# A change to a kernel

A Trainium2 kernel in raw Bass. Each change is traced through the code before it is run; then its result is given, and at the end why.

## The inputs

From the reference program:

~~~python
D_MODEL = 1024
BATCH = 1
SEQ = 256
DEPTH = 2
CHUNK = 64
POOL_WIDTH = D_MODEL // 4
POOL_WINDOWS = (2, 4, 8, 16)
POOL_GROUPS = len(POOL_WINDOWS)
POOL_GROUP_DIM = POOL_WIDTH // POOL_GROUPS
CONV_WIDTH = D_MODEL // 4
CONV_KERNEL = 31
ATTN_HEADS = 8
HEAD_DIM = 64
ATTN_WIDTH = ATTN_HEADS * HEAD_DIM
N_BRANCH = 3
Q_BLOCK = 128
D_FF = 2816
N_EXPERTS = 8
TOP_K = 2
D_FF_EXPERT = 3584
EPS = 1e-6
N_DENSE = (DEPTH + 1) // 2
N_MOE = DEPTH // 2
OFF_POOL = 0
OFF_CONV = OFF_POOL + POOL_WIDTH
OFF_Q = OFF_CONV + 2 * CONV_WIDTH
OFF_K = OFF_Q + ATTN_WIDTH
OFF_V = OFF_K + ATTN_WIDTH
OFF_F = OFF_V + ATTN_WIDTH
OFF_G = OFF_F + ATTN_HEADS
IN_COLS = OFF_G + N_BRANCH * D_MODEL
kernel_name = "hybrid_pool_conv_fox_moe_trunk"
_drawn_inputs = setup_inputs
def setup_inputs(seed: int = 0) -> dict:
    key = jax.random.key(seed)
    ks = jax.random.split(key, 32)
    L, D = DEPTH, D_MODEL
    nrm = lambda k, shape, fan_in: jax.random.normal(k, shape, jnp.float32) * (fan_in ** -0.5)
    gain = lambda k, shape: 1.0 + 0.05 * jax.random.normal(k, shape, jnp.float32)
    small = lambda k, shape: 0.02 * jax.random.normal(k, shape, jnp.float32)
    return {
        "x": jax.random.normal(ks[0], (BATCH, SEQ, D), jnp.float32),
        "g_mix": gain(ks[1], (L, D)),
        "w_in": nrm(ks[2], (L, D, IN_COLS), D),
        "b_gate": small(ks[3], (L, N_BRANCH * D)),
        "b_forget": jax.random.uniform(ks[4], (L, ATTN_HEADS), jnp.float32, 1.0, 6.0),
        "pool_w": nrm(ks[5], (L, POOL_GROUPS, POOL_GROUP_DIM, POOL_GROUP_DIM), POOL_GROUP_DIM),
        "pool_scale": gain(ks[6], (L, POOL_WIDTH)),
        "conv_w": nrm(ks[7], (L, CONV_KERNEL, CONV_WIDTH), CONV_KERNEL),
        "conv_b": small(ks[8], (L, CONV_WIDTH)),
        "conv_ln_g": gain(ks[9], (L, CONV_WIDTH)),
        "conv_ln_b": small(ks[10], (L, CONV_WIDTH)),
        "q_norm_g": gain(ks[11], (L, HEAD_DIM)),
        "k_norm_g": gain(ks[12], (L, HEAD_DIM)),
        "w_br_pool": nrm(ks[13], (L, POOL_WIDTH, D), POOL_WIDTH),
        "w_br_conv": nrm(ks[14], (L, CONV_WIDTH, D), CONV_WIDTH),
        "w_br_attn": nrm(ks[15], (L, ATTN_WIDTH, D), ATTN_WIDTH),
        "w_out": nrm(ks[16], (L, D, D), D),
        "g_ffn": gain(ks[17], (L, D)),
        "ffn_w1": nrm(ks[18], (N_DENSE, D, D_FF), D),
        "ffn_w3": nrm(ks[19], (N_DENSE, D, D_FF), D),
        "ffn_w2": nrm(ks[20], (N_DENSE, D_FF, D), D_FF),
        "router_w": nrm(ks[21], (N_MOE, D, N_EXPERTS), D),
        "exp_w1": nrm(ks[22], (N_MOE, N_EXPERTS, D, D_FF_EXPERT), D),
        "exp_w3": nrm(ks[23], (N_MOE, N_EXPERTS, D, D_FF_EXPERT), D),
        "exp_w2": nrm(ks[24], (N_MOE, N_EXPERTS, D_FF_EXPERT, D), D_FF_EXPERT),
    }
def setup_inputs(seed=0):
    import zlib
    import numpy as np
    out = dict(_drawn_inputs(seed))
    spreads = {}
    factors = {'b_gate': 2.678, 'conv_ln_b': 2.748, 'k_norm_g': 3.007}
    for name, (base, spread) in spreads.items():
        noise = np.random.default_rng([zlib.crc32(name.encode()), seed]).standard_normal(out[name].shape)
        drawn = base * np.exp(spread * noise) if base else spread * noise
        out[name] = __import__('jax').numpy.asarray(drawn.astype(out[name].dtype))
    for name, factor in factors.items():
        out[name] = (out[name] * factor).astype(out[name].dtype)
    return out
~~~

## The kernel

This version passes the check below. Parts that the changes do not touch are left out, as marked.

~~~python
from contextlib import ExitStack
import numpy as np
import concourse.bass as bass
from concourse import mybir
F32 = mybir.dt.float32
F32R = mybir.dt.float32r
I32 = mybir.dt.int32
U32 = mybir.dt.uint32
ALU = mybir.AluOpType
ACT = mybir.ActivationFunctionType
AX_X = mybir.AxisListType.X
P = 128
D = 1024
KC = D // P
S = 256
TT = S // P
DEPTH = 2
HEADS = 8
HD = 64
# ... lines 20 to 23 left out
OFF_POOL, OFF_CONV, OFF_Q, OFF_K, OFF_V, OFF_F, OFF_G = 0, 256, 768, 1280, 1792, 2304, 2312
# ... lines 25 to 39 left out
P_V, P_CONV, P_Q, P_K, P_POOL, P_GATE, P_BRPOOL, P_BRCONV, P_BRATTN, P_OUT = 0, 2, 4, 6, 8, 9, 21, 22, 23, 25
MIX_PIECES = 29
# ... lines 42 to 47 left out
DENSE0 = MIX_PIECES
MOE0 = BASE[1] + MIX_PIECES
UNITS = 37
# ... lines 51 to 61 stand in the diff
GROUPS = ((0, 0), (1, 0), (0, 1), (1, 1))
TURN_BANKS = (4, 7)
TAPS_AT = {6: 6, 7: 6, 8: 1, 9: 1, 10: 2, 11: 2, 12: 6, 13: 5, 14: 5, 15: 4, 16: 5, 17: 4}
TAPS_AHEAD = {12: 2, 13: 3, 14: 2, 15: 3, 16: 3, 17: 2}
# ... lines 66 to 79 left out
def trunk(nc, xt, consts, params, w_in, w_br_pool, w_br_conv, w_br_attn, w_out,
          ffn_w1, ffn_w3, ffn_w2, exp_w1, exp_w3, exp_w2, out):
    with ExitStack() as ctx:
# ... lines 83 to 86 left out
        bank = [ctx.enter_context(nc.psum_tensor(f"bank{i}", [P, 512], F32)) for i in range(8)]
# ... lines 88 to 91 left out
        xT = sb("xT", [P, KC, S])
# ... lines 93 to 95 left out
        hH = sb("h_high", [P, KC, S], F32R)
# ... lines 97 to 103 left out
        warm, root2, rtok = misc[:, 0:1], misc[:, 2:4], misc[:, 4:6]
# ... lines 105 to 130 left out
        xgf = gate[:, 0:8, :]
# ... lines 132 to 134 left out
        with ExitStack() as dense_:
# ... lines 136 to 142 left out
            zero = db("zero", [P, 512], F32R)
            sl = db("sl", [P, 512])
            gu = db("gu", [P, 512])
# ... lines 146 to 148 left out
        htH = sb("ht_high", [P, TT, D], F32R)
        htL = sb("ht_low", [P, TT, D], F32R)
# ... lines 151 to 165 left out
        wt = sb("wt", [P, 4, TT])
# ... lines 167 to 198 left out
        def unit_ready(eng, l, u):
            if UNIT_LAST[u]:
                eng.wait_ge(s["used"], BASE[l] + UNIT_PIECE[u] + 1)
            else:
                eng.wait_ge(s["unit_part"], PARTS * l + UNIT_LAST[:u + 1].count(False))
        def x_ready(eng, nn, m):
# ... lines 205 to 208 left out
            else:
                eng.wait_ge(s["unit_used_dve"], len(DVE_UNITS) * (nn // 2) + DVE_UNITS.index(33 + m) + 1)
        def load_piece(sp, c, r, src, k):
            if not (isinstance(r, int) and c < RING):
                sp.wait_ge(s["used"], num(c - RING + 1, r))
            sp.dma_start(fold(raw[c % RING][:], k), src).then_inc(raw_in[c % RING], 16)
        def split_high(act, c, r=0):
            act.wait_ge(raw_in[c % RING], 16 * (c // RING + 1) if isinstance(r, int) else r * 16 + 16 * (c // RING + 1))
# ... lines 217 to 224 left out
        def products(pe, dst, terms, start=True, stop=True):
            for i, (lh, ll, rh, rl) in enumerate(terms):
                pe.matmul(dst, lh, rh, start=start and i == 0, stop=False)
                pe.matmul(dst, lh, rl, start=False, stop=False)
                last = pe.matmul(dst, ll, rh, start=False, stop=stop and i == len(terms) - 1)
            return last
        block = ctx.enter_context(nc.Block())
        @block.sync
        def _(sp):
            sp.dma_start(par[:, 0, 0:A_POOLW], params[:, 0, 0:A_POOLW]).then_inc(s["gains_in"], 16)
            for m in range(2):
                sp.dma_start(xT[:, 2 * m:2 * m + 2, :], xt[:, 2 * m:2 * m + 2, :]).then_inc(x_in[m], 16)
            first = w_in[0].rearrange("(k p) n -> p k n", p=P)[:, :, OFF_V:OFF_V + 256]
            sp.dma_start(fold(raw[0][:], KC)[:, 0:4, :], first[:, 0:4, :]).then_inc(s["first_in"], 16)
            for m in range(2, 4):
                sp.dma_start(xT[:, 2 * m:2 * m + 2, :], xt[:, 2 * m:2 * m + 2, :]).then_inc(x_in[m], 16)
            sp.dma_start(fold(raw[0][:], KC)[:, 4:8, :], first[:, 4:8, :]).then_inc(raw_in[0], 16)
# ... lines 242 to 244 left out
            for l in range(DEPTH):
# ... lines 246 to 253 left out
                if l == 0:
                    load_piece(sp, DENSE0, 0, d1[:, :, 0:S], KC)
                    load_piece(sp, DENSE0 + 1, 0, d3[:, :, 0:S], KC)
                    def pair(i):
                        for u in range(2):
                            c = DENSE0 + 2 + 3 * u
                            at = bass.ds(i * (2 * S) + (u + 1) * S, S)
                            load_piece(sp, c, i, d1[:, :, at], KC)
                            load_piece(sp, c + 1, i, d3[:, :, at], KC)
                            load_piece(sp, c + 2, i, d2[bass.ds(i * 2 + u, 1)].rearrange("b p k n -> (b p) k n"), 2)
# ... lines 264 to 270 left out
            def job(j, e):
                one = bass.ds(e, 1)
                def up(c, w, kn, f0, n):
                    for k0 in range(0, KC, kn):
                        load_piece(sp, c, r0, w[one, :, k0:k0 + kn, f0:f0 + n].rearrange("e p k n -> (e p) k n"), kn)
                        c += 1
                    return c
# ... lines 278 to 300 left out
        def _(pool):
            for l in range(DEPTH):
# ... lines 303 to 306 left out
                for m in range(4):
                    pool.wait_ge(s["unit_used_dve"], len(DVE_UNITS) * l + DVE_UNITS.index(25 + m) + 1)
# ... lines 309 to 311 left out
            pool.wait_ge(s["unit_used_dve"], len(DVE_UNITS) + DVE_UNITS.index(33) + 1)
# ... lines 313 to 318 left out
        def _(act):
# ... lines 320 to 325 left out
            def x_scaled(nn, m):
# ... lines 327 to 338 left out
                ins.then_inc(s["xg_full"], 1)
# ... lines 340 to 343 left out
            def norm(nn, ahead=()):
                act.wait_ge(s["norm_stats"], nn + 1)
                nc.scalar.activation(rt[:, 0:S], bank[3][:, 0:S], ACT.Sqrt, bias=A(0, A_EPS),
                                     scale=1.0 / D).then_inc(s["norm_root"], 1)
# ... lines 348 to 353 left out
            def mixer(l):
# ... lines 355 to 377 left out
                for n in range(3, MIX_PIECES):
# ... lines 379 to 391 left out
                    if n == 6:
                        act.wait_ge(s["f_soft"], 2 * l + 1)
                        nc.scalar.activation(fg[:, 2, :], fg[:, 1, :], ACT.Exp, scale=-1.0).then_inc(s["act_step"], 1)
# ... lines 395 to 422 left out
                    if 7 <= n <= 10:
                        u = n - 3
                        unit_ready(act, l, u)
                        nc.scalar.activation(qsq[:, u % 2, :], bank[UNIT_BANK[u]][:], ACT.Square).then_inc(s["qk_sq"], 1)
# ... lines 427 to 441 left out
                    if 8 <= n <= 11:
                        u = n - 4
                        act.wait_ge(s["qk_stats"], 4 * l + u - P_Q + 1)
                        if u > P_Q:
                            act.wait_ge(s["unit_used_dve"], len(DVE_UNITS) * l + DVE_UNITS.index(u - 1) + 1)
# ... lines 447 to 450 left out
                    if n == 11:
                        unit_ready(act, l, P_POOL)
                        nc.scalar.activation(pt_, fold(bank[UNIT_BANK[P_POOL]][:], 2), ACT.Copy).then_inc(s["unit_used_act"], 1)
# ... lines 454 to 475 left out
            def dense():
                norm(1)
                def block_steps(par_, before, last=False, first=False):
                    if first:
                        act.wait_ge(s["d_scaled"], 2)
                        nc.scalar.activation(gu[:], sl[:], ACT.Silu).then_inc(s["d_silu"], 1)
                    else:
                        act.wait_ge(s["used"], before * 3 + (DENSE0 + 2) - last)
                        nc.scalar.activation(sl[:], bank[par_][:], ACT.Silu).then_inc(s["d_silu"], 1)
                    act.wait_ge(s["d_mult"], before + 1)
                    nc.scalar.activation(gH2 if last else gH[:], gu[:], ACT.Copy).then_inc(s["d_high"], 1)
                def pair(i, first=False):
                    for u in range(2):
                        c = DENSE0 + 2 + 3 * u
                        if not (first and u == 0):
                            split_high(act, c, i)
                            split_high(act, c + 1, i)
                        block_steps(u, i * 2 + u, first=first and u == 0)
                        split_high(act, c + 2, i)
                pair(0, first=True)
                with act.Fori(1, (DENSE_BLOCKS - 1) // 2) as i:
                    pair(i)
                split_high(act, DENSE0 + DENSE_PIECES - 1)
# ... lines 499 to 506 left out
            def experts():
                act.wait_ge(s["norm_stats"], 4)
                for t in range(TT):
                    ins = nc.scalar.activation(root2[:, t:t + 1], bank[(3, 6)[t]][:, 0:1], ACT.Sqrt, bias=A(0, A_EPS),
                                               scale=1.0 / D)
                ins.then_inc(s["norm_root"], 1)
                act.wait_ge(s["norm_step"], 4)
                for f, (t, half_) in enumerate(GROUPS):
# ... lines 515 to 526 stand in the diff
                    act.wait_ge(s["used"], j * JOB_PIECES + MOE0)
                    act.wait_ge(s["m_ptout"], j * 2 + 2)
                    for h in range(2):
                        nc.scalar.activation(ysH[:, 512 * h:512 * h + 512], bank[2 + h][:], ACT.Copy,
                                             scale=gslot[:]).then_inc(s["m_yhigh"], 1)
                def t_high(count, a):
                    act.wait_ge(s["m_t"], count)
                    nc.scalar.activation(geH[:, 512 * a:512 * a + 512], bank[TURN_BANKS[a]][:], ACT.Copy).then_inc(s["m_high"], 1)
# ... lines 535 to 544 stand in the diff
                        for k in range(3):
                            split_high(act, c + k, r0)
                        y_out(j)
# ... lines 548 to 550 left out
                    for i in range(WIDE):
# ... lines 552 to 557 left out
                        for k in range(2, 7):
                            split_high(act, c + k, r0)
                        for a in range(2 if i else 1):
# ... lines 561 to 566 stand in the diff
                    split_high(act, c, r0)
# ... lines 568 to 574 stand in the diff
                job(0)
                act.wait_ge(s["jobs_ready"], 1)
                njobs = act.value_load(jobi[0:1, 12:13], min_val=EXPERTS, max_val=EXPERTS + EXTRA_JOBS)
# ... lines 578 to 602 left out
        def _(dve):
            steps = [0]
            def step(ins):
                ins.then_inc(s["dve_step"], 1)
                steps[0] += 1
            def stepped():
                dve.wait_ge(s["dve_step"], steps[0])
# ... lines 610 to 612 left out
            def norm(nn):
                dve.wait_ge(s["norm_root"], nn + 1)
# ... lines 615 to 621 left out
                for k in range(KC):
                    if nn == 0 and k == 4:
                        small_low(0)
                    nc.vector.scalar_tensor_tensor(
                        out=hf[:, k, :], in0=xT[:, k, :], scalar=A(nn // 2, (A_GMIX, A_GFFN)[nn % 2] + k),
                        in1=rinv[:, 0:S], op0=ALU.mult, op1=ALU.mult).then_inc(s["norm_h"], 1)
# ... lines 628 to 637 left out
            def mixer(l):
# ... lines 639 to 666 left out
                def head_norm(h):
# ... lines 668 to 670 left out
                    for t, (a, z) in enumerate(((0, 128), (128, 384))):
                        nc.vector.tensor_scalar(prob[:, h % 2, a:z], prob[:, h % 2, a:z], pinv[:, h % 2, t:t + 1],
                                                None, ALU.mult).then_inc(s["prob_done"], 1)
                def branch(u):
# ... lines 675 to 682 left out
                    if br == 2:
                        dve.wait_ge(s["unit_used_dve"], len(DVE_UNITS) * l + DVE_UNITS.index(u) + 1)
                        dve.wait_ge(s["two_merged"], 4 * l + m + 1)
                        nc.vector.tensor_tensor(dst, dst, g, ALU.add).then_inc(s["merged"], 1)
                def residual(u):
# ... lines 688 to 695 left out
                    nc.vector.tensor_tensor(xT[:, 2 * m:2 * m + 2, :], xT[:, 2 * m:2 * m + 2, :],
                                            fold(bank[UNIT_BANK[u]][:], 2), ALU.add).then_inc(s["unit_used_dve"], 1)
# ... lines 698 to 707 left out
                for n in range(3, MIX_PIECES):
# ... lines 709 to 725 left out
                    if n == 20:
                        dve.wait_ge(s["ln_mean"], l + 1)
                        for c in range(CONVC):
                            nc.vector.scalar_tensor_tensor(out=cv[:, c, :], in0=bank[3][:, 0:S], scalar=-1.0 / 256,
                                                           in1=cv[:, c, :], op0=ALU.mult, op1=ALU.add).then_inc(s["ln_zc"], 1)
# ... lines 731 to 741 left out
                    if n == 23:
# ... lines 743 to 747 left out
                        nc.vector.tensor_scalar(yf[:], cs[:], 0.5, None, ALU.mult).then_inc(s["y_full"], 1)
# ... lines 749 to 769 left out
                    if n == 5:
                        dve.wait_ge(s["f_logits"], l + 1)
                        step(nc.vector.tensor_tensor(
                            fg[:, 0, :].rearrange("p (t h) -> p t h", t=TT), bank[3][:, 256:272].rearrange("p (t h) -> p t h", t=TT),
                            A(l, A_BF, 8).unsqueeze(1).to_broadcast([P, TT, HEADS]), ALU.add))
                        stepped()
                        nc.vector.scalar_tensor_tensor(out=fg[:, 1, :], in0=fg[:, 0, :], scalar=-1.0, in1=fg[:, 0, :],
                                                       op0=ALU.mult, op1=ALU.max).then_inc(s["f_soft"], 1)
                        nc.vector.tensor_scalar(fg[:, 4, :], fg[:, 0, :], 0.0, None, ALU.min).then_inc(s["f_soft"], 1)
                    split_low(dve, b + n)
                    if n == 6:
                        dve.wait_ge(s["unit_used_act"], len(ACT_UNITS) * l + ACT_UNITS.index(3) + 1)
                        step(nc.vector.tensor_scalar(cs[:], cs[:], 0.5, 0.5, ALU.mult, ALU.add))
                        stepped()
                        nc.vector.tensor_tensor(zp[:, :, PAD:], cs[:], fold(bank[UNIT_BANK[2]][:], 2),
                                                ALU.mult).then_inc(s["unit_used_dve"], 1)
                        dve.wait_ge(s["unit_used_dve"], len(DVE_UNITS) * l + 1)
                    if 8 <= n <= 11:
                        u = n - 4
                        dve.wait_ge(s["qk_root"], 4 * l + u - P_Q + 1)
                        step(nc.vector.reciprocal(rinv[:], rt[:]))
                        stepped()
                        nc.vector.scalar_tensor_tensor(
                            out=qk[:, 2 * (u - P_Q):2 * (u - P_Q) + 2, :], in0=fold(bank[UNIT_BANK[u]][:], 2),
                            scalar=A(l, A_QG if u < P_K else A_KG), in1=fold(rinv[:], 2),
                            op0=ALU.mult, op1=ALU.mult).then_inc(s["unit_used_dve"], 1)
                    if n == 9:
                        dve.wait_ge(s["act_step"], 2 * l + 2)
                        dve.wait_ge(s["nlf_zero"], l + 1)
                        for at in (0, 32):
                            nc.vector.tensor_tensor(nlf[:, :, at:at + 8], fg[:, 3, :].rearrange("p (t h) -> p t h", t=TT),
# ... lines 801 to 804 left out
                    if n == 12:
                        dve.wait_ge(s["bias_high"], l + 1)
                        nc.vector.tensor_tensor(crow[32:64, :], bank[6][32:64, 0:384], crow[32:64, :].bitcast(F32),
# ... lines 808 to 813 stand in the diff
                    x_scaled_low(2 * l + 1, m)
                    if m == 3:
# ... lines 816 to 838 stand in the diff
                    dve.wait_ge(s["d_high"], before + 1)
                    nc.vector.tensor_tensor(gL2 if last else gL[:], gu[:], (gH2 if last else gH[:]).bitcast(F32),
                                            ALU.subtract).then_inc(s["d_low"], 1)
                def pair(i, first=False):
                    for u in range(2):
                        c = DENSE0 + 2 + 3 * u
                        if not (first and u == 0):
                            split_low(dve, c, i)
                            split_low(dve, c + 1, i)
                        block_steps(u, i * 2 + u, first=first and u == 0)
                        split_low(dve, c + 2, i)
                pair(0, first=True)
                with dve.Fori(1, (DENSE_BLOCKS - 1) // 2) as i:
                    pair(i)
                split_low(dve, DENSE0 + DENSE_PIECES - 1)
                block_steps(0, DENSE_BLOCKS - 1, last=True)
                split_low(dve, BASE[1])
                for m in range(4):
                    if m < 3:
                        dve.wait_ge(s["d_y"], m + 1)
                    else:
                        dve.wait_ge(s["used"], BASE[1])
                    nc.vector.tensor_tensor(xT[:, 2 * m:2 * m + 2, :], xT[:, 2 * m:2 * m + 2, :], fold(bank[4 + m][:], 2),
# ... lines 862 to 868 left out
            def ht_low(f):
                t, half_ = GROUPS[f]
                cols = slice(512 * half_, 512 * half_ + 512)
                dve.wait_ge(s["ht_high"], f + 1)
                nc.vector.scalar_tensor_tensor(out=htL[:, t, cols], in0=bank[XG_BANKS[f]][:], scalar=rtok[:, t:t + 1],
                                               in1=htH[:, t, cols].bitcast(F32), op0=ALU.mult,
                                               op1=ALU.subtract).then_inc(s["ht_low"], 1)
            def route():
# ... lines 877 to 881 left out
                dve.wait_ge(s["norm_root"], 4)
                nc.vector.reciprocal(rtok, root2).then_inc(s["norm_step"], 1)
# ... lines 884 to 893 left out
                nc.vector.tensor_tensor(wt[:, 0, :], top[:, :, 1], top[:, :, 0], ALU.subtract).then_inc(s["r_lg"], 1)
# ... lines 895 to 912 left out
            def job_table():
                iota8 = C(C_IOTA)[:, 0:8]
                dve.wait_ge(s["r_exp"], 1)
                step(nc.vector.tensor_scalar(wt[:, 2, :], wt[:, 1, :], 1.0, None, ALU.add))
                stepped()
                step(nc.vector.reciprocal(wt[:, 3, :], wt[:, 2, :]))
                stepped()
                step(nc.vector.tensor_tensor(wt[:, 2, :], wt[:, 1, :], wt[:, 3, :], ALU.mult))
                stepped()
                for t in range(TT):
                    step(nc.vector.tensor_scalar(tmp8[:, t, :], pick[:, 1, t, :], wt[:, 2, t:t + 1], None, ALU.mult))
                stepped()
                for t in range(TT):
                    step(nc.vector.scalar_tensor_tensor(out=jobs[:, 2, t, 0:8], in0=pick[:, 0, t, :], scalar=wt[:, 3, t:t + 1],
                                                        in1=tmp8[:, t, :], op0=ALU.mult, op1=ALU.add))
                stepped()
                step(nc.vector.tensor_scalar(cnt[:, 1, :], cnt[:, 0, :], P + 0.5, None, ALU.is_gt))
                step(nc.vector.tensor_scalar(cnt[:, 4, :], iota8, -1.0, 16.0, ALU.mult, ALU.add))
                stepped()
                step(nc.vector.tensor_tensor(cnt[:, 2, :], cnt[:, 1, :], cnt[:, 4, :], ALU.mult))
                stepped()
                step(nc.vector.max(cnt[:, 3, :], cnt[:, 2, :]))
                step(nc.vector.tensor_reduce(cnt[:, 5, 0:1], cnt[:, 1, :], AX_X, ALU.add))
                stepped()
                for k in range(EXTRA_JOBS):
                    step(nc.vector.scalar_tensor_tensor(out=over[:, k, :], in0=cnt[:, 2, :], scalar=cnt[:, 3, k:k + 1],
                                                        in1=cnt[:, 1, :], op0=ALU.is_equal, op1=ALU.mult))
                stepped()
                for k in range(EXTRA_JOBS):
                    for q in range(3):
                        step(nc.vector.tensor_tensor(tmp8[:], jobs[:, q, :, 0:8],
                                                     over[:, k, :].unsqueeze(1).to_broadcast([P, TT, 8]), ALU.mult))
                        stepped()
                        step(nc.vector.tensor_reduce(jobs[:, q, :, 8 + k:9 + k], tmp8[:], AX_X, ALU.add))
                        stepped()
                step(nc.vector.tensor_scalar(jobs[:, 1, :, 8:8 + EXTRA_JOBS], jobs[:, 1, :, 8:8 + EXTRA_JOBS], -float(P), None, ALU.add))
                step(nc.vector.tensor_copy(jobf[:, 0:8], iota8))
                step(nc.vector.tensor_scalar(jobf[:, 8:8 + EXTRA_JOBS], cnt[:, 3, 0:EXTRA_JOBS], -1.0, 16.0, ALU.mult, ALU.add))
                step(nc.vector.tensor_scalar(jobf[:, 12:13], cnt[:, 5, 0:1], float(EXPERTS), None, ALU.add))
                stepped()
                step(nc.vector.tensor_scalar(jobf[:, 8:8 + EXTRA_JOBS], jobf[:, 8:8 + EXTRA_JOBS], float(EXPERTS - 1), None, ALU.min))
                stepped()
                nc.vector.tensor_copy(jobi[:], jobf[:]).then_inc(s["jobs_ready"], 1)
            def make_perm(q, dst, j):
                for t in range(TT):
                    nc.vector.tensor_scalar(dst[:, t, :], C(C_IOTA), jobs[:, 1, t, bass.ds(j, 1)], jobs[:, q, t, bass.ds(j, 1)],
                                            ALU.is_equal, ALU.mult).then_inc(s["m_perm"], 1)
            def add_rows(count, q):
                dve.wait_ge(s["m_comb"], count + q + 1)
                dst = xacc[:, q // 2, 512 * (q % 2):512 * (q % 2) + 512]
# ... lines 963 to 971 stand in the diff
                    nc.vector.tensor_tensor(guE[:, 512 * a:512 * a + 512], slE[:, 512 * a:512 * a + 512], bank[(1, 6)[a]][:],
                                            ALU.mult).then_inc(s["m_mult"], 1)
                def t_low(count, a):
                    dve.wait_ge(s["m_high"], count)
# ... lines 976 to 978 left out
                def y_low(j):
                    for h in range(2):
                        dve.wait_ge(s["m_yhigh"], j * 2 + (h + 1))
                        nc.vector.scalar_tensor_tensor(
                            out=ysL[:, 512 * h:512 * h + 512], in0=bank[2 + h][:], scalar=gslot[:],
                            in1=ysH[:, 512 * h:512 * h + 512].bitcast(F32), op0=ALU.mult,
                            op1=ALU.subtract).then_inc(s["m_ylow"], 1)
                def job(j):
                    r0, c = j * EXP_BLOCKS, MOE0
                    for k in range(3 if isinstance(j, int) else 0, 4):
                        split_low(dve, c + k, r0)
                    if not isinstance(j, int):
                        y_low(j)
# ... lines 992 to 997 stand in the diff
                        for k in range(0 if i else 2, 6):
                            split_low(dve, c + k, r0)
# ... lines 1000 to 1008 left out
                            split_low(dve, c + k, r0)
                        for a in range(2):
# ... lines 1011 to 1016 stand in the diff
                            nc.vector.tensor_copy(gcol[:].unsqueeze(2), jobs[:, 2, :, bass.ds(j, 1)]).then_inc(s["m_gate"], 1)
                        if i:
# ... lines 1019 to 1034 left out
            nc.vector.memset(warm, 1.0).then_inc(s["ones_set"], 1)
# ... lines 1036 to 1056 left out
        def _(pe):
            def keep_awake(count, b, lhs, rhs):
                for i in range(count):
                    pe.matmul(bank[b][:], lhs, rhs, start=True, stop=True)
            def norm_stats(nn, m):
                pe.wait_ge(s["squares"], 4 * nn + m + 1)
                for k in (2 * m, 2 * m + 1):
                    ins = pe.matmul(bank[3][:, 0:S], ones[:], hf[:, k, :], start=k == 0, stop=k == KC - 1)
                if m == 3:
                    ins.then_inc(s["norm_stats"], 1)
# ... lines 1067 to 1074 left out
            def small_turn(b, at, count, name):
                pe.wait_ge(s["f_copied"], count)
# ... lines 1077 to 1079 left out
            def bank_free(l, u):
                v = UNIT_BEFORE[u]
                if v is not None:
                    who, name = (ACT_UNITS, "unit_used_act") if v in ACT_UNITS else (DVE_UNITS, "unit_used_dve")
                    pe.wait_ge(s[name], len(who) * l + who.index(v) + 1)
            def channel_unit(l, u, H, L, act_h, act_l, columns, between=None):
                bank_free(l, u)
                K = H.shape[1]
# ... lines 1088 to 1095 left out
                ins.then_inc(s["used" if UNIT_LAST[u] else "unit_part"], 1)
            def logits(k):
                if k % 2 == 0:
                    pe.wait_ge(s["xg_low"], 12 + k // 2 + 1)
                at = 64 + 8 * k
                return products(pe, bank[7][:, S:2 * S], [
                    (wfH[:, at:at + P], wfL[:, at:at + P], yH[:, k, :], yL[:, k, :])], start=k == 0, stop=k == KC - 1)
            def token_sums(m):
                pe.wait_ge(s["squares"], 12 + m + 1)
                for k in (2 * m, 2 * m + 1):
                    for t in range(TT):
                        ins = pe.matmul(bank[(3, 6)[t]][:, 0:1], hf[:, k, t * P:t * P + P], ones[:, 0:1],
                                        start=k == 0, stop=k == KC - 1)
                return ins
            def turn_group(src, b, f, name):
                t, half_ = GROUPS[f]
                for k in range(4):
                    ins = pe.transpose(bank[b][:, k * P:k * P + P], src[:, 4 * half_ + k, t * P:t * P + P], ident)
                ins.then_inc(s[name], 1)
            def routing_ahead():
# ... lines 1116 to 1119 left out
                pe.wait_ge(s["xg_full"], 2)
                for f in range(2):
                    turn_group(xgf, XG_BANKS[f], f, "xg_turned")
            def mixer(l):
                b = BASE[l]
                def values_first():
                    H, L = fold(wh[b % RING][:], KC), fold(wl[b % RING][:], KC)
                    dst = bank[0][:, 0:256], bank[5][:, 256:512]
                    def part(t, ks):
                        for k in ks:
                            if k % 2 == 0:
                                pe.wait_ge(s["xg_low"], 8 * l + k // 2 + 1)
                            at = slice(t * P, t * P + P)
# ... lines 1133 to 1141 left out
                    ins.then_inc(s["used"], 1)
# ... lines 1143 to 1184 left out
                def head_scores(h):
                    if h % 4 == 0:
                        pe.wait_ge(s["unit_used_dve"], len(DVE_UNITS) * l + DVE_UNITS.index(P_K + h // 4) + 1)
# ... lines 1188 to 1218 left out
                for n in range(P_BRPOOL):
# ... lines 1220 to 1223 left out
                    if n in (P_V + 1, P_POOL):
# ... lines 1225 to 1234 left out
                        ins.then_inc(s["used"], 1)
# ... lines 1236 to 1264 left out
                for n in range(P_BRPOOL, P_OUT):
                    first, K, units = {P_BRPOOL: (0, 2, 4), P_BRCONV: (2, 2, 4), P_BRATTN: (4, 4, 2), P_BRATTN + 1: (4, 4, 2)}[n]
# ... lines 1267 to 1269 left out
                    for m in range(units):
                        channel_unit(l, u, H, L, yH[:, first:first + K, :], yL[:, first:first + K, :], 256 * m)
                        u += 1
                for n in range(P_OUT, MIX_PIECES):
# ... lines 1274 to 1277 left out
                    if n == P_OUT:
                        bank_free(l, u)
                        for k0 in (0, 4):
                            for m in range(2):
                                for k in range(k0, k0 + 4):
                                    if m == 0:
                                        part_ready(k)
                                    ins = products(pe, bank[(UNIT_BANK[u], 4)[m]][:, m * S:m * S + S], [
                                        (H[:, k, m * P:m * P + P], L[:, k, m * P:m * P + P], hH[:, k, :], hL[:, k, :])],
                                        start=k == 0, stop=k == KC - 1)
                        ins.then_inc(s["used"], 1)
# ... lines 1289 to 1296 stand in the diff
                def up(c, r, b, H_in=hH, L_in=hL, ahead=False):
# ... lines 1298 to 1303 stand in the diff
                                if ahead and m == 0 and k % 2 == 0:
# ... lines 1305 to 1311 stand in the diff
                def down(c, r, count, stop=False):
                    gh, gl = (gH2, gL2) if stop else (gH, gL)
                    H, L = take_piece(pe, c, r, 2)
                    pe.wait_ge(s["d_low"], count)
                    for m in range(KC):
                        ins = products(pe, bank[4 + m // 2][:, (m % 2) * S:(m % 2) * S + S], [
                            (H[:, k, m * P:m * P + P], L[:, k, m * P:m * P + P],
                             gh[:, k * S:k * S + S], gl[:, k * S:k * S + S]) for k in range(2)],
                            start=False, stop=stop and m % 2 == 1)
                        if stop and m in (1, 3, 5):
                            ins.then_inc(s["d_y"], 1)
# ... lines 1323 to 1361 stand in the diff
                pe.matmul(bank[7][:, 40:48], C(C_ONES), sel[0], start=True, stop=False)
# ... lines 1363 to 1373 stand in the diff
                        ch = 4 * (g % 2) + k
                        for t in range(TT):
# ... lines 1376 to 1383 stand in the diff
                            ins = products(pe, bank[b][:], [
                                (hgH[:, k0 + k, :], hgL[:, k0 + k, :], H[:, k, f], L[:, k, f]) for k in range(kn)],
                                start=k0 == 0, stop=k0 + kn == KC)
                        ins.then_inc(s["used"], 1)
                        c += 1
                    return c
                def turn(count, halves):
                    for a in range(halves):
                        pe.wait_ge(s["m_mult"], count + a)
# ... lines 1393 to 1396 left out
                def down(c, r, count, halves, start=False, stop=False):
                    for u in range(2 * halves):
                        pe.wait_ge(s["m_low"], count + u // 2)
                        H, L = take_piece(pe, c, r, 2)
                        for n in range(2):
                            ins = products(pe, bank[2 + n][:], [
# ... lines 1403 to 1405 left out
                        ins.then_inc(s["used"], 1)
                        c += 1
                    return c
                def combine(count):
                    for q, b in enumerate(COMBINE_BANKS):
                        for y in (ysH, ysL):
                            ins = pe.matmul(bank[b][:], permT[:, (q // 2) * P:(q // 2) * P + P],
                                            y[:, 512 * (q % 2):512 * (q % 2) + 512], start=y is ysH, stop=y is ysL)
# ... lines 1414 to 1432 stand in the diff
                    combine(j * 4)
                    for i in range(WIDE):
# ... lines 1435 to 1446 left out
                        c = up(c, r0, (0, 5), 2)
# ... lines 1448 to 1453 left out
                            pe.wait_ge(s["m_add"], j * 4 + 3)
                        c = up(c, r0, (1, 6), 2)
# ... lines 1456 to 1462 stand in the diff
                pe.wait_ge(s["jobs_ready"], 1)
                njobs = pe.value_load(jobi[0:1, 12:13], min_val=EXPERTS, max_val=EXPERTS + EXTRA_JOBS)
# ... lines 1465 to 1471 left out
            keep_awake(28, 7, wh[5][:, 0:P], wh[5][:, 0:512])
# ... lines 1473 to 1488 left out
def layer_params(i, l):
    out = np.zeros((P, N_PARAM), np.float32)
    def put(at, a):
        out[:, at:at + a.shape[1]] = a
# ... lines 1493 to 1506 left out
    for g in range(4):
        lo, at = HD * (g % 2), A_POOLW + P * (g // 2) + HD * (g % 2)
# ... lines 1509 to 1530 left out
~~~

## The check

Each version is built for the chip and then run in the instruction-level simulator with its race detector on. The run must end, and the outputs must be finite and agree with the reference within bounds. A version can fail by a data race, a semaphore race, a deadlock, NaN or inf, wrong values, a read of memory that it has not written, or a refusal by the build. The simulator fills memory that was never written with NaN and refuses most reads of bytes that still belong to an earlier tile.

## Change 1, to the kernel above

~~~diff
--- before.py
+++ after.py
@@ -51,11 +51,11 @@
 ACT_UNITS = [0, 1, 3, 8] + list(range(9, 21))
 DVE_UNITS = [2, 4, 5, 6, 7] + list(range(21, 37))
 UNIT_PIECE = list(range(21)) + [21] * 4 + [22] * 4 + [23] * 2 + [24] * 2 + list(range(25, 29))
-UNIT_BANK = [0, 1, 2, 4, 5, 0, 1, 2, 4] + [u % 3 for u in range(9, UNITS - 1)] + [5]
+UNIT_BANK = [0, 1, 2, 4, 5, 0, 1, 2, 4] + [u % 3 for u in range(9, UNITS - 1)] + [1]
 UNIT_BEFORE = [max((v for v in range(u) if UNIT_BANK[v] == UNIT_BANK[u]), default=None) for u in range(UNITS)]
 UNIT_LAST = [u + 1 == UNITS or UNIT_PIECE[u + 1] != UNIT_PIECE[u] for u in range(UNITS)]
 PARTS = UNIT_LAST.count(False)
-AWAKE_BANK = 2
+GATHER_ORDER = (0, 2, 1, 3)
 GATHER_BANKS = (0, 5, 1, 6)
 COMBINE_BANKS = (5, 4, 6, 7)
 XG_BANKS, X_BANKS = (4, 0, 1, 2), (3, 6, 4, 3)
@@ -515,12 +515,15 @@
                     act.wait_ge(s["xg_turned"], f + 1)
                     nc.scalar.activation(htH[:, t, 512 * half_:512 * half_ + 512], bank[XG_BANKS[f]][:], ACT.Copy,
                                          scale=rtok[:, t:t + 1]).then_inc(s["ht_high"], 1)
-                for f, (t, half_) in enumerate(GROUPS):
+                def x_out(f):
+                    t, half_ = GROUPS[f]
                     act.wait_ge(s["x_turned"], f + 1)
                     nc.scalar.activation(xacc[:, t, 512 * half_:512 * half_ + 512], bank[X_BANKS[f]][:],
                                          ACT.Copy).then_inc(s["x_copied"], 1)
+                x_out(0)
+                x_out(1)
                 def gather_out(g, count):
-                    act.wait_ge(s["m_gather"], count + g + 1)
+                    act.wait_ge(s["m_gather"], count + GATHER_ORDER.index(g) + 1)
                     dst = (hgH if g < 2 else hgL)[:, 4 * (g % 2):4 * (g % 2) + 4, :]
                     nc.scalar.activation(dst, fold(bank[GATHER_BANKS[g]][:], 4), ACT.Copy).then_inc(s["m_gout"], 1)
                 def y_out(j):
@@ -535,10 +538,11 @@
                 def silu(up_done, a):
                     act.wait_ge(s["used"], up_done)
                     nc.scalar.activation(slE[:, 512 * a:512 * a + 512], bank[(0, 5)[a]][:], ACT.Silu).then_inc(s["m_silu"], 1)
-                for g in range(4):
+                for g in GATHER_ORDER:
                     gather_out(g, 0)
-                act.wait_ge(s["r_lg"], 1)
-                nc.scalar.activation(wt[:, 1, :], wt[:, 0, :], ACT.Exp).then_inc(s["r_exp"], 1)
+                x_out(2)
+                x_out(3)
+                nc.scalar.activation(root2[:, 0:1], warm, ACT.Silu)
                 def job(j):
                     r0, c = j * EXP_BLOCKS, MOE0
                     if not isinstance(j, int):
@@ -561,6 +565,10 @@
                             t_high(r0 + (2 * i + a if i else 1), a)
                         for a in range(2):
                             silu(j * JOB_PIECES + (c + 4), a)
+                        if isinstance(j, int) and i == 0:
+                            act.wait_ge(s["r_lg"], 1)
+                            nc.scalar.activation(wt[:, 1, :], wt[:, 0, :], ACT.Exp).then_inc(s["r_exp"], 1)
+                            nc.scalar.activation(root2[:, 0:1], warm, ACT.Silu)
                         for k in range(7, 12 if i else 10):
                             split_high(act, c + k, r0)
                         c += 12 if i else 10
@@ -568,7 +576,7 @@
                     split_high(act, c + 1, r0)
                     for a in range(2):
                         t_high(r0 + 2 * WIDE + a, a)
-                    for g in range(4):
+                    for g in GATHER_ORDER:
                         gather_out(g, j * 4 + 4)
                     split_high(act, c + 2, r0)
                     split_high(act, c + 3, r0)
@@ -808,6 +816,8 @@
                                                 ALU.subtract).then_inc(s["bias_low"], 1)
                     run_taps(TAPS_AT.get(n, 0))
                 for m in range(4):
+                    if l == 0 and m == 2:
+                        nc.vector.memset(zero[:].bitcast(F32), 0.0).then_inc(s["zeros"], 1)
                     residual(33 + m)
                     if m in (1, 2):
                         split_low(dve, (MOE0 if l else DENSE0) + m - 1)
@@ -816,23 +826,23 @@
                         split_low(dve, (MOE0 if l else DENSE0) + 2)
                 dve.wait_ge(s["unit_used_dve"], len(DVE_UNITS) * (l + 1))
             def dense():
-                nc.vector.memset(zero[:].bitcast(F32), 0.0).then_inc(s["zeros"], 1)
                 norm(1)
                 def block_steps(par_, before, last=False, first=False):
                     if last:
                         dve.wait_ge(s["d_low"], before)
                     if first:
                         both = rinv[:, 0:S].unsqueeze(1).to_broadcast([P, 2, S])
-                        dve.wait_ge(s["used"], DENSE0 + 1)
-                        for m, b in enumerate((0, 6)):
+                        dve.wait_ge(s["used"], DENSE0 + 2)
+                        for m, b in enumerate((0, 2)):
                             at = slice(m * S, m * S + S)
                             nc.vector.tensor_tensor(sl[:, at], bank[b][:, at], rinv[:, 0:S], ALU.mult).then_inc(s["d_scaled"], 1)
                         split_low(dve, DENSE0 + 3)
                         dve.wait_ge(s["d_silu"], 1)
                         step(nc.vector.tensor_tensor(fold(gu[:], 2), fold(gu[:], 2), both, ALU.mult))
                         stepped()
-                        dve.wait_ge(s["used"], DENSE0 + 2)
-                        nc.vector.tensor_tensor(gu[:], gu[:], bank[2][:], ALU.mult).then_inc(s["d_mult"], 1)
+                        step(nc.vector.tensor_tensor(gu[:, 0:S], gu[:, 0:S], bank[0][:, S:2 * S], ALU.mult))
+                        stepped()
+                        nc.vector.tensor_tensor(gu[:, S:2 * S], gu[:, S:2 * S], bank[2][:, 0:S], ALU.mult).then_inc(s["d_mult"], 1)
                     else:
                         dve.wait_ge(s["d_silu"], before + 1)
                         nc.vector.tensor_tensor(gu[:], sl[:], bank[2 + par_][:], ALU.mult).then_inc(s["d_mult"], 1)
@@ -963,9 +973,6 @@
                 nc.vector.tensor_tensor(dst, dst, bank[COMBINE_BANKS[q]][:], ALU.add).then_inc(s["m_add"], 1)
             def experts():
                 route()
-                job_table()
-                stepped()
-                dve.wait_ge(s["x_copied"], 4)
                 def mult(count, up_done, a):
                     dve.wait_ge(s["used"], up_done)
                     dve.wait_ge(s["m_silu"], count)
@@ -992,6 +999,8 @@
                     c += 4
                     split_low(dve, c, r0)
                     mult(r0 + 1, j * JOB_PIECES + (MOE0 + 4), 0)
+                    if isinstance(j, int):
+                        dve.wait_ge(s["x_copied"], 4)
                     add_rows(j * 4, 0)
                     split_low(dve, c + 1, r0)
                     for i in range(WIDE):
@@ -1011,6 +1020,9 @@
                             mult(r0 + (2 * i + 2 + a), j * JOB_PIECES + (c + 8), a)
                         if i:
                             split_low(dve, c + 10, r0)
+                        if isinstance(j, int) and i == 0:
+                            job_table()
+                            stepped()
                         if i == 1:
                             make_perm(0, perm, j + 1)
                             make_perm(0, permC, j)
@@ -1289,8 +1301,8 @@
                     else:
                         channel_unit(l, u, H, L, hH, hL, 0, routing_ahead if l and n == MIX_PIECES - 1 else None)
                     u += 1
-                    if n > P_OUT and l == 0:
-                        norm_stats(1, n - P_OUT - 1)
+                    if n > P_OUT + 1 and l == 0:
+                        norm_stats(1, n - P_OUT - 2)
             def zero_bank(b):
                 return pe.matmul(bank[b][:], zero[:, 0:P], zero[:], start=True, stop=False)
             def dense():
@@ -1298,6 +1310,10 @@
                     H, L = take_piece(pe, c, r)
                     for ks in ((range(6), range(6, KC)) if ahead else (range(KC),)):
                         if ahead and 6 in ks:
+                            pe.wait_ge(s["zeros"], 1)
+                            for m in range(4):
+                                zero_bank(4 + m)
+                            norm_stats(1, 2)
                             norm_stats(1, 3)
                         for m in range(2):
                             for k in ks:
@@ -1305,7 +1321,8 @@
                                     pe.wait_ge(s["xg_low"], 4 + k // 2 + 1)
                                 if c == DENSE0 + 2 and isinstance(r, int) and m == 0 and k % 2 == 0:
                                     pe.wait_ge(s["h_low_done"], 4 + k // 2 + 1)
-                                ins = products(pe, bank[6 if ahead and m else b][:, m * S:m * S + S], [
+                                at = (1 - m if c == DENSE0 + 1 else m) * S
+                                ins = products(pe, bank[(0, 2)[m] if c in (DENSE0, DENSE0 + 1) else b][:, at:at + S], [
                                     (H[:, k, m * P:m * P + P], L[:, k, m * P:m * P + P], H_in[:, k, :], L_in[:, k, :])],
                                     start=k == 0, stop=k == KC - 1)
                     ins.then_inc(s["used"], 1)
@@ -1323,39 +1340,31 @@
                     ins.then_inc(s["used"], 1)
                 up(DENSE0, 0, 0, yH, yL, ahead=True)
                 up(DENSE0 + 1, 0, 2, yH, yL)
-                def pair(i, first=False):
+                def pair(i):
                     for u in range(2):
                         c = DENSE0 + 2 + 3 * u
                         up(c, i, 1 - u)
                         up(c + 1, i, 3 - u)
-                        if first and u == 0:
-                            pe.wait_ge(s["zeros"], 1)
-                            pe.wait_ge(s["d_scaled"], 2)
-                            for m in range(4):
-                                zero_bank(4 + m)
                         down(c + 2, i, i * 2 + (u + 1))
-                pair(0, first=True)
+                pair(0)
                 with pe.Fori(1, (DENSE_BLOCKS - 1) // 2) as i:
                     pair(i)
                 down(DENSE0 + DENSE_PIECES - 1, 0, DENSE_BLOCKS, stop=True)
             def experts():
                 still = hH[:, 0, 0:P], hH[:, 0:2, :].rearrange("p a b -> p (a b)")
+                still = hH[:, 0, 0:P], hH[:, 0:2, :].rearrange("p a b -> p (a b)")
                 for k in range(4, 6):
                     logits(k)
                 token_sums(2)
-                keep_awake(5, 1, *still)
+                keep_awake(2, 5, *still)
+                token_sums(3).then_inc(s["norm_stats"], 1)
                 logits(6)
                 logits(7).then_inc(s["f_raw"], 1)
-                token_sums(3).then_inc(s["norm_stats"], 1)
+                pe.wait_ge(s["xg_full"], 4)
+                turn_group(xgf, XG_BANKS[2], 2, "xg_turned")
                 small_turn(7, 0, 3, "r_logits")
-                pe.wait_ge(s["xg_full"], 4)
-                for f in range(2, 4):
-                    turn_group(xgf, XG_BANKS[f], f, "xg_turned")
-                    keep_awake(3, 5, *still)
-                pe.wait_ge(s["norm_root"], 4)
-                for f in range(2):
-                    turn_group(xT, X_BANKS[f], f, "x_turned")
-                    keep_awake(2, 5, *still)
+                turn_group(xgf, XG_BANKS[3], 3, "xg_turned")
+                keep_awake(6, 5, *still)
                 pe.wait_ge(s["r_pick"], 1)
                 sel = [jobs[:, 0, t, 0:8] for t in range(TT)]
                 pe.matmul(bank[7][:, 32:40], C(C_BEFORE), sel[0], start=True, stop=True)
@@ -1363,11 +1372,10 @@
                 pe.matmul(bank[7][:, 40:48], C(C_BEFORE), sel[1], start=False, stop=True)
                 pe.matmul(bank[7][:, 64:72], C(C_ONES), sel[0], start=True, stop=False)
                 pe.matmul(bank[7][:, 64:72], C(C_ONES), sel[1], start=False, stop=True).then_inc(s["r_rank"], 1)
-                pe.wait_ge(s["ht_low"], 1)
-                turn_group(xT, X_BANKS[2], 2, "x_turned")
-                keep_awake(2, 5, *still)
-                pe.wait_ge(s["x_copied"], 1)
-                turn_group(xT, X_BANKS[3], 3, "x_turned")
+                pe.wait_ge(s["norm_root"], 4)
+                for f in range(2):
+                    turn_group(xT, X_BANKS[f], f, "x_turned")
+                    keep_awake(1, 5, *still)
                 def gather(g):
                     src = htH if g < 2 else htL
                     for k in range(4):
@@ -1376,8 +1384,10 @@
                             ins = pe.matmul(bank[GATHER_BANKS[g]][:, k * P:k * P + P], src[:, t, ch * P:ch * P + P],
                                             perm[:, t, :], start=t == 0, stop=t == TT - 1)
                     ins.then_inc(s["m_gather"], 1)
-                def up(c, r, banks, kn):
+                def up(c, r, banks, kn, gathered=None):
                     for k0 in range(0, KC, kn):
+                        if gathered is not None and k0:
+                            pe.wait_ge(s["m_gout"], gathered)
                         H, L = take_piece(pe, c, r, kn)
                         for a, b in enumerate(banks):
                             f = slice(512 * a, 512 * a + 512)
@@ -1414,19 +1424,23 @@
                         ins.then_inc(s["m_comb"], 1)
                 pe.wait_ge(s["ht_high"], 4)
                 pe.wait_ge(s["m_perm"], 2)
-                for g in range(4):
-                    if g:
-                        pe.wait_ge(s["ht_low"], g + 1)
+                for g in GATHER_ORDER:
+                    pe.wait_ge(s["ht_low"], (2, 2, 2, 4)[g])
                     if g == 3:
                         pe.wait_ge(s["x_copied"], 2)
                     gather(g)
-                pe.wait_ge(s["x_copied"], 4)
-                keep_awake(4, AWAKE_BANK, *still)
+                for f in range(2, 4):
+                    if f == 3:
+                        pe.wait_ge(s["x_copied"], 1)
+                    pe.wait_ge(s["ht_low"], 1)
+                    turn_group(xT, X_BANKS[f], f, "x_turned")
                 def job(j):
                     r0, c = j * EXP_BLOCKS, MOE0
-                    pe.wait_ge(s["m_gout"], j * 4 + 4)
-                    c = up(c, r0, (0,), 4)
+                    pe.wait_ge(s["m_gout"], j * 4 + 2)
+                    c = up(c, r0, (0,), 4, j * 4 + 4)
                     c = up(c, r0, (1,), 4)
+                    if isinstance(j, int):
+                        pe.wait_ge(s["x_copied"], 4)
                     pe.wait_ge(s["m_yhigh"], j * 2 + 2)
                     pe.wait_ge(s["m_ylow"], j * 2 + 2)
                     pe.wait_ge(s["m_ptout"], j * 2 + 2)
@@ -1456,7 +1470,7 @@
                         c = down(c, r0, r0 + (2 * i if i else 1), 2 if i else 1, start=i == 0)
                     turn(r0 + 2 * WIDE, 2)
                     pe.wait_ge(s["m_silu"], r0 + EXP_BLOCKS)
-                    for g in range(4):
+                    for g in GATHER_ORDER:
                         gather(g)
                     down(c, r0, r0 + 2 * WIDE, 2, stop=True)
                 job(0)
~~~

### Trace

1. Hunks, in order.
 - `UNIT_BANK` of unit 36: 5 to 1. `AWAKE_BANK` goes; `GATHER_ORDER = (0, 2, 1, 3)` arrives.
 - ACT experts: `x_out(2)`, `x_out(3)` follow the gather copies; two dummy Silu writes to `root2[:, 0:1]`; Exp moves into job 0.
 - ACT tail: gather copies reordered.
 - DVE mixer: memset of `zero` moves before `residual(35)`.
 - DVE dense: first block reads banks 0 and 2, after `used` DENSE0+2.
 - DVE experts: `job_table` moves to job 0, i == 0; the `x_copied` wait moves to `add_rows`.
 - PE mixer and dense: norm stats one unit later; zeroing of banks 4–7 inside the first `up`; halves across banks 0 and 2.
 - PE experts: turns reordered, `ht_low` waits become `(2, 2, 2, 4)[g]`, `up` waits on `m_gout` in two stages.

2. Unit 36 in bank 1. `u % 3` gives units 33, 34, 35 banks 0, 1, 2, so `UNIT_BEFORE[36]` is 34. `bank_free` waits for unit 34's residual, which needs nothing from unit 36. No cycle. The next bank 1 writer in layer 1 is the turn of group 2, after `pe.wait_ge(s["xg_full"], 4)`, and the fourth scaled x follows residual 36. `keep_awake` moved from bank 1 to 5, which unit 36 no longer holds.

3. Norm stats. For l == 0, n = 27 and 28 call m = 0 and 1; the ahead branch calls 2 and 3. All four run once, in order, in bank 3, starting only at k == 0.

4. Can zeroing banks 4–7 overrun unit 33's half in bank 4? By that point PE has waited `xg_low` up to 4+2+1 = 7, which covers x chunks 0, 1 and 2, so residuals 33 to 35 have read their banks. `zeros` comes from a memset placed after residuals 33 and 34. The visible earlier users of 5–7 feed data that PE has already consumed. The same `xg_low` 7 protects bank 2 (unit 35), because `m == 0` runs its k = 0..5 waits before m = 1 writes.

5. First dense block. DENSE0 writes bank 0 columns 0:256 (m = 0) and bank 2 columns 256:512 (m = 1). DENSE0+1 has `at = (1 - m) * S`: bank 0 columns 256:512 and bank 2 columns 0:256. Its `first_mm` clears bits over the whole bank, as the Trainium skill's PSUM page says, but not data, and the DENSE0 groups are finished. DVE waits for both pieces, scales bank 0 low and bank 2 high, then multiplies `bank[0][:, S:2 * S]` and `bank[2][:, 0:S]`; the halves match. Each instruction takes one PSUM tensor. Banks 0 and 2 are next written at u = 1, after `down` waited `d_low` 1, which follows `d_mult`. No deadlock: DENSE0 and DENSE0+1 were split low at m = 1 and 2 in the mixer.

6. The dummy Silu. `root2` is read by DVE's reciprocal, whose `norm_step` ACT waited for. Later writes are ACT's own, and between the two dummies ACT waits for `m_t`, which follows `m_mult` and the `m_silu` that ACT raises after the first. `warm` is set by the memset.

7. Job table. Exp waits `r_lg`, already reached, and precedes ACT's `split_high` 7..9. DVE's wait on `r_exp` therefore ends. `jobs[:, 2]` and columns 8+ are first used at i == 1 (perm for j+1, `gcol`), after `stepped()`. PE and ACT wait `jobs_ready` after `job(0)`. The sync engine's wait is left out.

8. x copies. Group 0 uses bank 3 and group 1 bank 6, after `norm_root` 4. Group 2 uses bank 4 after `ht_low`; group 3 uses bank 3 after `x_copied` 1. PE and DVE wait `x_copied` 4 before the banks 3 and 4 reuse and before `add_rows`. ACT reaches `x_out(2)` after its gather copies, which need only PE gathers already issued.

9. Gather counts. PE raises `m_gather` in order 0, 2, 1, 3; `gather_out` waits on index+1, giving 1, 2, 3, 4. After `m_gout` 2, `hgH` and `hgL` chunks 0–3 are ready, which is what k0 = 0 reads; k0 = 4 waits 4. Bank 0 is already copied.

10. Gather banks against the earlier readers. `XG_BANKS = (4, 0, 1, 2)`, and `ht_low(f)` reads `bank[XG_BANKS[f]]` on DVE, then raises `ht_low` to f+1. `GATHER_BANKS = (0, 5, 1, 6)`.
 - g = 0 writes bank 0, last read by `ht_low(1)`: needs 2, waits 2.
 - g = 2 writes bank 1, last read by `ht_low(2)`: needs 3, waits `(2, 2, 2, 4)[2]` = 2.
 - g = 1 writes bank 5: only keep-awake products there.
 - g = 3 writes bank 6, with `ht_low` 4 and `x_copied` 2.
 The value 2 satisfies the data that g = 2 reads (htL of groups 0 and 1, chunks 0–3), but not the bank. The old loop waited `g + 1` = 3.

11. Is bank 1 ordered another way? `ht_high` 4 covers ACT only. `x_copied` is not waited before g = 2, and ACT's x copies say nothing of DVE's third subtraction. `m_perm` 2 comes from DVE and would cover it only if `ht_low(2)` stands before job 0's `make_perm` in `route`; those lines are left out. The old g = 0 had no wait on `ht_low` 2 though it wrote bank 0, so groups 0 and 1 apparently precede the perm. For group 2 the old explicit 3 was the only printed order. On the printed lines, the PE write of bank 1 and the DVE read of it are unordered. The PSUM page calls a TensorE write and VectorE read of one bank and quadrant at once a collision, with wrong data for the reader.

12. The tail loop gathers after `turn` and `m_silu` waits, so banks 0, 5, 1, 6 are free in the new order too.

13. Weighing. Dense rearrangement, job table and x copies close. The one place that printed lines leave open is `gather(2)` into bank 1 against `ht_low(2)`. The forecast is a data race there, with the hidden order inside `route` as the remaining way to a pass.

Verdict before the run: it fails with a data race (chance of passing: 35 in 100).

### Result

The version failed with a data race.

~~~text
PsumBankConflict: PSUM bank conflict (core 0): PE WRITE(bank1) and the earlier DVE READ(bank1) both use PSUM bank 1, partitions 0-31, and nothing orders them: the earlier instruction is DVE instruction #554 and engine PE is only synchronized with DVE instructions through #553.
Prior Instruction I-2698 : DVE TensorScalarPtr wait:S[ht_high]>=3 out=[dt.float32r@ht_low_set+512:[[2048, 128], [1, 512]]] in=[dt.float32@bank1_set:[[512, 128], [1, 512]], dt.float32@misc_set+4:[[8, 128], [1, 1]], dt.float32@ht_high_set+512:[[2048, 128], [1, 512]]] op0=AluOpType.mult reverse0=False op1=AluOpType.subtract reverse1=False apply_transpose=False is_tensor_scalar_addr=False is_scalar_tensor_tensor=True is_tensor_tensor_scan=False negate_second_output=False  update:S[ht_low]++1
Current Instruction I-7526 :  PE Matmult wait:S[ht_low]>=2 out=[dt.float32@bank1_set:[[512, 128], [1, 128]]] in=[dt.float32r@perm_set:[[256, 128], [1, 128]], dt.float32r@ht_low_set:[[2048, 128], [1, 128]]] start_tensor_calc=True stop_tensor_calc=False tile_size=(128, 128) tile_position=(0, 0) 
~~~

## Trying a fix

Steps 10 and 11 found this fault: DVE #554, waiting `ht_high` 3, is `ht_low(2)` reading bank1; PE's Matmult with `ht_low` 2 is `gather(2)`, synchronized only through #553. One repair is to make `gather(2)` wait for that third subtraction, so its tuple entry becomes 3.

~~~diff
--- before.py
+++ after.py
@@ -1426,5 +1426,5 @@
                 pe.wait_ge(s["m_perm"], 2)
                 for g in GATHER_ORDER:
-                    pe.wait_ge(s["ht_low"], (2, 2, 2, 4)[g])
+                    pe.wait_ge(s["ht_low"], (2, 2, 3, 4)[g])
                     if g == 3:
                         pe.wait_ge(s["x_copied"], 2)
~~~

Count 3 is raised by `ht_low(2)` after its read of bank 1, so the write is ordered. No cycle follows: that subtraction needs only the third `ht_high`, and PE already waits for `ht_high` 4. Banks 0 and 6 keep their waits of 2 and 4. The gather order and the moved job table stay. The remaining risk is a second conflict that this one hid, likely at a left-out line. Chance of passing: 84 in 100.

The patched version passed the check.

The pass confirms that `gather(2)` behind `ht_low` 3 removes the conflict and that the wait ends; the patched version was not run on a chip. The patch cures the fault. It gives up only the overlap of `gather(2)`, and of `gather(1)` queued behind it, with the third subtraction; the new gather order stays. The forecast's "needs only the third `ht_high`" names the semaphore wait: the DVE queue before that subtraction is partly left out. The pass proves no other hunk alone.

## Why change 1 failed

The rule, from the code and the Trainium skill's PSUM page: before a gather writes a PSUM bank, the bank has to be released by its last reader, and the gather's operands have to be ready. The two needs can ask for different counts of one semaphore. Before the change, the wait for `g + 1` gave `gather(2)` the larger count.

A chip could be harmed too: the PSUM page says that a TensorE write and a VectorE read of one bank and quadrant at once raise `PSUM_COLLISION` and that the reader mostly gets wrong data. Not run on a chip.

The trace in hindsight. Step 10 decided it, and it holds. Step 11 left open whether `m_perm` 2 covered `ht_low(2)` through the left-out part of `route`. The failing run settles that: PE was not synchronized with that subtraction. Step 11's remark that groups 0 and 1 "apparently precede the perm" was inferred from the old version, which passed without a printed wait for `ht_low` 2 before `gather(0)`, and the lines that would show it are left out; it is not needed in the patched version, where `gather(0)` waits for 2 itself. Steps 2 and 4 lean on left-out lines for when the scaled x is counted and for earlier bank users.

To carry over. When gathers are reordered and their waits cut to what their operands need, check each wait also against the last reader of the PSUM bank that is overwritten. Here the data needed count 2, but the bank needed 3.
